# A change to a kernel

A Trainium2 kernel in raw Bass. Each change is traced through the code before it is run; then its result is given, and at the end why.

## The inputs

From the reference program:

~~~python
D_MODEL = 1024
BATCH = 1
SEQ = 512
DEPTH = 1
DEC_BATCH = 8
DEC_SEQ = 1
PAST_LEN = 256
PAGE_SIZE = 128
MIX_W = D_MODEL
GROUP_W = MIX_W // 4
POOL_W = GROUP_W
POOL_WINDOWS = (2, 4, 8, 16)
POOL_GROUP = POOL_W // len(POOL_WINDOWS)
POOL_KEEP = max(POOL_WINDOWS) - 1
RG_W = GROUP_W
RG_HEADS = 4
RG_BLOCK = RG_W // RG_HEADS
RG_CONV = 4
RG_C = 8.0
HEAD_DIM = 64
N_HEADS = GROUP_W // HEAD_DIM
N_KV = 2
GQA = N_HEADS // N_KV
CMP_BLOCK = 32
CMP_STRIDE = 16
SEL_BLOCK = 64
SEL_TOPK = 16
WINDOW = 512
Q_BLOCK = 128
SC_W = GROUP_W
SC_CONV = 3
N_GROUPS = 4
EXP_PER_GROUP = 8
N_EXPERTS = N_GROUPS * EXP_PER_GROUP
TOP_E = 2
D_EXPERT = 512
MOE_BLOCK = 128
EPS = 1e-6
SPLIT_SIZES = (POOL_W, RG_W, RG_W, N_HEADS * HEAD_DIM, 6 * N_KV * HEAD_DIM, 3 * N_HEADS, 3 * SC_W)
N_IN = sum(SPLIT_SIZES)
kernel_name = 'hymba_pool_rglru_nsa_shortconv_hmoe_step'
~~~

The reference program's inputs, by name, type and shape:

~~~text
x_prompt: float32 [1, 512, 1024]
x_sample: float32 [8, 1, 1024]
cache_nsa: float32 [1, 20, 128, 4, 2, 64]
state_win_kv: float32 [1, 8, 256, 2, 2, 64]
state_pool: float32 [1, 8, 15, 256]
state_rg_conv: float32 [1, 8, 3, 256]
state_rg_h: float32 [1, 8, 256]
state_sc_conv: float32 [1, 8, 2, 256]
page_table: int32 [8, 2]
norm_mix_g: float32 [1, 1024]
w_in: float32 [1, 1024, 2572]
pool_w: float32 [1, 4, 64, 64]
pool_scale: float32 [1, 256]
rg_conv_w: float32 [1, 4, 256]
rg_conv_b: float32 [1, 256]
rg_w_a: float32 [1, 4, 64, 64]
rg_b_a: float32 [1, 256]
rg_w_x: float32 [1, 4, 64, 64]
rg_b_x: float32 [1, 256]
rg_lambda: float32 [1, 256]
nsa_phi: float32 [1, 2, 2048, 64]
nsa_phi_b: float32 [1, 2, 64]
nsa_qk_g: float32 [1, 4, 64]
sc_conv_w: float32 [1, 3, 256]
sc_conv_b: float32 [1, 256]
mix_out_g: float32 [1, 1024]
w_out: float32 [1, 1024, 1024]
norm_ffn_g: float32 [1, 1024]
router_group_w: float32 [1, 1024, 4]
router_group_b: float32 [1, 4]
router_expert_w: float32 [1, 1024, 32]
router_expert_b: float32 [1, 32]
exp_w_gu: float32 [1, 32, 1024, 1024]
exp_w_down: float32 [1, 32, 512, 1024]
~~~

## The kernel

This version passes the check below. Parts that the changes do not touch are left out, as marked.

~~~python
import concourse.bass as bass
from concourse import mybir
from contextlib import ExitStack
F32 = mybir.dt.float32
BF16 = mybir.dt.bfloat16
I32 = mybir.dt.int32
U32 = mybir.dt.uint32
ALU = mybir.AluOpType
ACT = mybir.ActivationFunctionType
X_AXIS = mybir.AxisListType.X
D = 1024
SEQ = 512
NS = 8
T = SEQ + NS
HALF = T // 2
PAST = 256
PAGE = 128
GW = 256
HD = 64
NTILE = 5
KC = D // 128
# ... lines 22 to 24 left out
N_CMP_P = SEQ // 16
N_CMP_S = PAST // 16
N_CHUNK = N_CMP_P + NS * N_CMP_S
# ... lines 28 to 33 left out
EPS = 1e-6
# ... lines 35 to 39 left out
W_LAST = 256 + 12
NORM_STEP = 8
N_PAIR = 16
TILES = [4, 0, 1, 2, 3]
PROJ_TILES = [0, 4, 1, 2, 3]
PAGE_BUFS = 4
SAMPLES_AT = {1: (0,), 2: (1, 2), 3: (3, 4, 5), "end": (6, 7)}
ROWS = [128] * 4 + [NS]
COL = [0, 128, 256, 384, SEQ]
P_POOL_SCALE, P_CONV_W, P_CONV_B, P_BA, P_BX, P_LAM = 0, 2, 10, 12, 14, 16
P_SC_W, P_SC_B, P_OUT_G, P_PHI_B, P_QG, P_KCG, P_FFN_G, P_ROWS = 18, 24, 26, 34, 36, 37, 38, 46
def psum_jobs():
    jobs, turn = [], [0]
    def take(name, bank=None):
        if bank is None:
            bank = turn[0] % 6
            turn[0] += 1
        jobs.append((name, bank))
    def feature(g, halves=(0, 1)):
# ... lines 59 to 68 stand in the diff
        if i < 4:
            take(f"B{i}")
            take(f"C{i}")
        if i == 0:
            take("params")
            take("states")
        if last is not None:
            take(f"K{last}")
            if last < 4:
                take(f"R{last}")
        for b in SAMPLES_AT.get(i, ()):
# ... lines 80 to 85 stand in the diff
        take(f"sR{b}")
# ... lines 87 to 94 stand in the diff
    take("VT")
    take("cs")
# ... lines 97 to 99 left out
    feature("R")
# ... lines 101 to 119 left out
        for kv in range(2):
# ... lines 121 to 125 left out
        for kv in range(2):
# ... lines 127 to 155 left out
def layer_kernel(nc, a, o):
    jobs = psum_jobs()
    bank_of, turn_of, uses = {}, {}, [0] * 8
    for name, bank in jobs:
# ... lines 160 to 162 left out
    with ctx:
# ... lines 164 to 167 left out
        class Region:
            def __init__(self, name, floats):
                self.t, self.n, self.at = sb(name, [128, floats]), floats, 0
            def cut(self, floats, pattern=None, **dims):
                assert self.at + floats <= self.n, (self.at, floats, self.n)
                v = self.t[:, self.at:self.at + floats]
                self.at += floats
                return v.rearrange(pattern, **dims) if pattern else v
            def rewind(self, at=0):
                self.at = at
        reg_a = Region("reg_a", 12288)
        reg_b = Region("reg_b", 12288)
        reg_x = Region("reg_x", 5120)
        reg_h = Region("reg_h", 5120)
# ... lines 182 to 188 stand in the diff
        xn = reg_h.cut(5120, "p (t d) -> p t d", t=5)
        xnT = reg_b.cut(8 * T, "p (c t) -> p c t", c=8)
        w_slot = [reg_w.cut(2048, "p (c n) -> p c n", c=8) for _ in range(W_SLOTS)]
        w_last = reg_w.t[:, 6144:6144 + 8 * W_LAST].rearrange("p (c n) -> p c n", c=8)
        reg_h.rewind()
        rows = reg_h.cut(2560, "p (t f) -> p t f", t=5)
        win = reg_h.cut(1280, "p (t f) -> p t f", t=5)
# ... lines 196 to 209 stand in the diff
        vw_cache = reg_a.cut(2048, "p (b g f) -> p b g f", b=NS, g=2)
        smp_kT = [reg_a.cut(514, "p (r t) -> p r t", r=2) for _ in range(2)]
        reg_b.at = 6208
# ... lines 213 to 271 left out
        scale = reg_h.cut(20)
# ... lines 273 to 291 left out
        ident = small.cut(128)
        ones = small.cut(128)
# ... lines 294 to 304 left out
        params = small.cut(P_ROWS)
# ... lines 306 to 316 left out
        rt_w = small.cut(KC * 36, "p (c e) -> p c e", c=KC)
        rt_b = small.cut(36)
# ... lines 319 to 324 stand in the diff
        hrs = small.cut(40, "p (t h) -> p t h", t=5)
        gates = small.cut(60, "p (t h) -> p t h", t=5)
# ... lines 327 to 352 left out
        bank = [ctx.enter_context(nc.psum_tensor(f"bank{i}", [128, 512], F32)) for i in range(8)]
        x1_dram = nc.dram_tensor("ffn_in", [2 * T, D // 2], F32, kind="Internal").ap()
        x1_rows = x1_dram.rearrange("(t s) n -> t (s n)", s=2)
        bank_full = [sem(f"bank_full{i}") for i in range(8)]
        bank_read = [sem(f"bank_read{i}") for i in range(8)]
# ... lines 358 to 364 stand in the diff
            att_max att_pv cmp_max cmp_exp cmp_scaled yn_made yn_ss yn_rs yn_scaled sq_made nrm_made tails_made
            tails_stored x1_ss x1_asked x1_rs rtw_scaled x_reloaded yT_ready routed kc_squared yn_sq
# ... lines 367 to 373 stand in the diff
        smp_loaded = [sem(f"smp_loaded{i}") for i in range(PAGE_BUFS)]
        gu_loaded = [[sem(f"gu_loaded{i}_{part}") for part in range(GU_PARTS)] for i in range(3)]
        down_half_done = [sem("first_down_done"), S["down_done"]]
        gu_part_done = [sem(f"gu_part_done{part}") for part in range(GU_PARTS - 1)] + [S["gu_done"]]
        down_loaded = [[sem(f"down_loaded{i}_{half}") for half in range(2)] for i in range(3)]
        x_gathered = [sem(f"x_gathered{i}") for i in range(2)]
        y_scattered = [sem(f"y_scattered{i}") for i in range(2)]
        def claim(eng, job):
            if turn_of[job]:
                eng.wait_ge(bank_read[bank_of[job]], turn_of[job])
            return bank[bank_of[job]]
        def filled(ins, job):
            ins.then_inc(bank_full[bank_of[job]], 1)
        def taken(eng, job):
            eng.wait_ge(bank_full[bank_of[job]], turn_of[job] + 1)
            return bank[bank_of[job]]
        def copied(ins, job):
            ins.then_inc(bank_read[bank_of[job]], 1)
        def drained(eng, job):
            eng.wait_ge(bank_read[bank_of[job]], turn_of[job] + 1)
# ... lines 394 to 417 left out
        @block.sync
# ... lines 419 to 425 stand in the diff
                width = W_LAST if n == W_SLOTS - 1 else 256
# ... lines 427 to 434 left out
            for half in range(2):
                lo = 64 * half
                eng.dma_start(par_rows[P_PHI_B:P_PHI_B + 2, lo:lo + 64], a["nsa_phi_b"].rearrange("l c d -> (l c) d")).then_inc(S["par_loaded"], 16)
# ... lines 438 to 441 left out
            eng.dma_start(st_pool[:, :], a["state_pool"].rearrange("l b k c -> (l b k) c")).then_inc(S["states_loaded"], 16)
# ... lines 443 to 452 stand in the diff
                eng.dma_start(pool_w[lo:lo + 64, j, lo:lo + 64], a["pool_w"][0, k]).then_inc(S["blocks_loaded"], 16)
# ... lines 454 to 456 left out
            for b in range(NS):
                k = b % PAGE_BUFS
                if b >= PAGE_BUFS:
                    eng.wait_ge(bank_full[bank_of[f"sK{b - PAGE_BUFS}"]], turn_of[f"sK{b - PAGE_BUFS}"] + 1)
# ... lines 461 to 468 stand in the diff
            readers = ["A3", "A3", "B3", "C3", "FU11", "FX11"]
# ... lines 470 to 476 left out
            eng.dma_start(rt_b[:, 0:4], a["router_group_b"].rearrange("l d -> (l d)").partition_broadcast(128)).then_inc(S["rtw_loaded"], 16)
            eng.dma_start(rt_b[:, 4:36], a["router_expert_b"].rearrange("l d -> (l d)").partition_broadcast(128)).then_inc(S["rtw_loaded"], 16)
# ... lines 479 to 481 left out
            for h in range(4):
                eng.dma_start(ynsa[0:NS, 4, HD * h:HD * h + HD], smp_o2[h:32:4, :]).then_inc(S["smp_o_moved"], 16)
            eng.wait_ge(S["qk_normed"], NTILE)
            eng.dma_start(o["rows_p"].rearrange("l b (t p) c k d -> p (l b t) (c k d)", p=128), rows[:, 0:4, :]).then_inc(S["rows_stored"], 16)
            eng.dma_start(o["rows_s"].rearrange("l b t c k d -> (l b t) (c k d)"), rows[0:NS, 4, :]).then_inc(S["rows_stored"], 16)
            eng.dma_start(o["win_p"].rearrange("l b (t p) c k d -> p (l b t) (c k d)", p=128), win[:, 0:4, :]).then_inc(S["rows_stored"], 16)
            eng.dma_start(o["win_s"].rearrange("l b t c k d -> (l b) t (c k d)")[:, PAST - 1, :], win[0:NS, 4, :]).then_inc(S["rows_stored"], 16)
            eng.wait_ge(bank_full[bank_of["FB11"]], turn_of["FB11"] + 1)
            for half in range(2):
                src = a["w_out"].rearrange("l (c p) n -> p (l c) n", p=128)[:, :, 512 * half:512 * half + 512]
                eng.dma_start(w_out[half], src).then_inc(S["wout_loaded"], 16)
# ... lines 493 to 496 left out
            def load_gu(e, g, free=None, parts=range(GU_PARTS)):
                width = KC // GU_PARTS
                for part in parts:
# ... lines 500 to 502 left out
                    src = gu_dram[bass.ds(e, 1)].rearrange("e p s c n -> (e p) s c n")[:, lo // 4, lo % 4:lo % 4 + width, :]
                    eng.dma_start(gu_w[g][:, lo:lo + width, :], src).then_inc(gu_loaded[g][part], 16)
            def load_down(e, g, free=None):
                for half in range(2):
                    if free is not None:
                        eng.wait_ge(down_half_done[half], free)
                    src = down_dram[bass.ds(e, 1)].rearrange("e p s c n -> (e p) s c n")[:, half]
                    eng.dma_start(down_w[g][:, half], src).then_inc(down_loaded[g][half], 16)
# ... lines 511 to 519 left out
            eng.wait_ge(S["yn_sq"], NTILE)
# ... lines 521 to 543 left out
            eng.sem_inc(S["outputs_done"], 1)
# ... lines 545 to 548 left out
        def _(eng):
            link = chain_of(eng, "pool_chain")
            link(eng.memset(ident, 0.0))
            eng.affine_select(out=ident, in_=ident, compare_op=ALU.not_equal, fill=1.0, base=0, pattern=[[-1, 128]], channel_multiplier=1).then_inc(S["ident_made"], 1)
# ... lines 553 to 562 left out
            eng.sem_inc(S["blocks_zeroed"], 1)
# ... lines 564 to 593 left out
            eng.sem_inc(S["consts_made"], 1)
# ... lines 595 to 636 left out
            drained(eng, "params")
            eng.wait_ge(S["rtw_loaded"], 16 * 4)
            eng.tensor_tensor(rt_w, rt_w, params[:, P_FFN_G:P_FFN_G + 8].unsqueeze(2).to_broadcast([128, KC, 36]), ALU.mult).then_inc(S["rtw_scaled"], 1)
# ... lines 640 to 646 left out
            eng.wait_ge(S["ffn_in_stored"], 16 * NTILE)
            eng.wait_ge(S["x1_stored"], 16 * NTILE)
# ... lines 649 to 655 left out
            with eng.Fori(0, rounds) as r:
                n = N_EXP * r
                eng.wait_ge(S["idx_made"], r + 1)
                eng.sem_inc(S["gather_asked"], 1)
                gather(0)
                gather(1)
                for e in range(N_EXP):
                    if e + 2 < N_EXP:
                        eng.wait_ge(S["xe_turned"], n + e + 1)
                        eng.sem_inc(S["gather_asked"], 1)
                        gather(e + 2)
                    eng.wait_ge(S["y_copied"], n + e + 3)
                    eng.sem_inc(S["scatter_asked"], 1)
                    if e:
                        eng.wait_ge(y_scattered[(e - 1) % 2], 16 * N_EXP * r + 32 * ((e + 1) // 2))
                        eng.sem_inc(S["scatter_asked"], 1)
                    add_rows(e)
                for b in range(2):
                    eng.wait_ge(y_scattered[b], 16 * N_EXP * (r + 1))
                    eng.sem_inc(S["scatter_asked"], 1)
                eng.sem_inc(S["round_scattered"], 1)
        @block.scalar
# ... lines 678 to 691 stand in the diff
                    eng.wait_ge(bank_full[bank_of["xTb3"]], turn_of["xTb3"] + 1)
# ... lines 693 to 698 stand in the diff
                    copy(rows[0:NS, 4, 256:512], ps[64:64 + NS, 0:256])
# ... lines 700 to 712 stand in the diff
                if i == 4:
                    eng.wait_ge(S["params_made"], 1)
                v = ps[:, 0:4 * r].rearrange("p (g t) -> p g t", g=4)
                eng.activation(qT[:, :, c:c + r], v[:, 0:2, :], ACT.Copy, scale=qg_scaled)
# ... lines 717 to 726 stand in the diff
                    drained(eng, "K4")
                copy(smp_kT[b % 2][:, :, 256:257], kT[:, :, SEQ + b:SEQ + b + 1])
                ps = taken(eng, f"sK{b}")
                copied(copy(smp_kT[b % 2][:, :, 0:256], ps[:, :].rearrange("p (r t) -> p r t", r=2)), f"sK{b}")
            for n, i in enumerate(PROJ_TILES):
                kv_rows(n, i)
                if i == 0:
# ... lines 734 to 736 left out
                    eng.activation(sp[:, 1, :], sp[:, 0, :], ACT.Exp, scale=-1.0).then_inc(S["sp_exp"], 1)
# ... lines 738 to 743 left out
            eng.activation(gates[:, 0:4, :], gates[:, 0:4, :], ACT.Tanh, scale=0.5)
            eng.activation(gates[0:NS, 4, :], gates[0:NS, 4, :], ACT.Tanh, scale=0.5).then_inc(S["gates_tanh"], 1)
# ... lines 746 to 756 stand in the diff
                for j in range(2):
                    ps = taken(eng, f"F{g}{j}0")
# ... lines 759 to 768 left out
            eng.dma_start(o["win_s"].rearrange("l b t c k d -> (l b) t (c k d)")[:, 0:PAST - 1, :], win_state[:, 1:PAST, :]).then_inc(S["states_stored"], 16)
            features("U", u_ext, u_smp[:, :, :], POOL_KEEP)
            drained(eng, "FU11")
            eng.sem_inc(S["u_copied"], 1)
# ... lines 773 to 776 left out
            eng.sem_inc(S["f_copied"], 1)
# ... lines 778 to 793 left out
            eng.sem_inc(S["f_copied"], 1)
# ... lines 795 to 840 left out
            def square_outputs(made, tiles):
                eng.wait_ge(S["yn_made"], made)
                for i in tiles:
                    r = ROWS[i]
                    eng.activation(reg_a.t[0:r, sq_at[i]:sq_at[i] + GW], ynsa[0:r, i, :], ACT.Square, accum_out=yss[0:r, i:i + 1]).then_inc(S["yn_sq"], 1)
# ... lines 846 to 881 left out
            def square(n, half):
# ... lines 883 to 889 left out
                eng.activation(scratch, x1[0:r, i, at], ACT.Square, scale=1.0 / 32, accum_out=x1_sq[0:r, n, half:half + 1]).then_inc(S["x1_ss"], 1)
# ... lines 891 to 898 left out
            def store_rows(n):
# ... lines 900 to 902 left out
                eng.dma_start(y_rows, x1[0:r, i, :]).then_inc(S["x1_stored"], 16)
                eng.dma_start(x1_rows[COL[i]:COL[i] + r], x1[0:r, i, :]).then_inc(S["ffn_in_stored"], 16)
# ... lines 905 to 910 left out
            eng.wait_ge(S["x1_smp"], 1)
# ... lines 912 to 916 left out
            for n in range(1, NTILE):
                drained(eng, f"Y{TILES[n]}.0")
                square(n, 0)
            for n in range(1, NTILE):
                x1_turned(n, 0)
                drained(eng, f"Y{TILES[n]}.1")
# ... lines 923 to 930 left out
            eng.sem_inc(S["y_copied"], 2)
            def expert(e, n, b, reused=None):
                eng.wait_ge(S["gu_done"], n + 1)
                eng.activation(silu[b], bank[2 + b][:, 0:256], ACT.Silu, scale=slot_scale[:, 1, bass.ds(e, 1)]).then_inc(S["silu_done"], 1)
# ... lines 935 to 937 left out
                eng.activation(y_out[b], bank[6 + b][:, :], ACT.Copy, scale=slot_scale[:, 0, bass.ds(e, 1)]).then_inc(S["y_copied"], 1)
            with eng.Fori(0, rounds) as r:
                eng.wait_ge(S["round_open"], r + 1)
                eng.wait_ge(S["slot_gates_made"], r + 1)
# ... lines 942 to 947 left out
        def _(eng):
            def mm(out, lhsT, rhs, start, stop):
                return eng.matmul(out, lhsT, rhs, start=start, stop=stop, skip_group_check=True)
# ... lines 951 to 968 stand in the diff
                    for w in range(4):
                        weights = w_last if w == 3 else w_slot[w]
                        ins = mm(ps[32 * w:32 * w + NS, 0:weights.shape[2]], xnT[:, c, SEQ:T], weights[:, c, :], c == 0, c == KC - 1)
                filled(ins, "A4")
            def project(i):
                for name, slots in (("A", (0, 1)), ("B", (2,)), ("C", (3,))):
                    ps = claim(eng, f"{name}{i}")
                    for k, w in enumerate(slots):
# ... lines 977 to 983 left out
            def turn_qk(n):
                i = PROJ_TILES[n]
                r = ROWS[i]
                eng.wait_ge(S["qk_normed"], n + 1)
# ... lines 988 to 997 left out
            def sample_scores(b):
                drained(eng, f"sK{b}")
                for r, name in enumerate(("SS", "SW")):
                    ps = claim(eng, name) if b == 0 else bank[bank_of[name]]
                    ins = mm(ps[0:32, 0:257], q_masked[:, 32 * b:32 * b + 32], smp_kT[b % 2][:, r, :], b == 0, b == NS - 1)
# ... lines 1003 to 1008 left out
            def sample_keys(b):
# ... lines 1010 to 1017 stand in the diff
                    turn(ps[:, 128 * g:128 * g + 128], page_k[b % PAGE_BUFS][:, g, 256:384])
                for g in range(2):
                    ins = turn(ps[:, 256 + 128 * g:384 + 128 * g], win_k[b % PAGE_BUFS][:, g, :])
# ... lines 1021 to 1025 left out
            for n, i in enumerate(PROJ_TILES):
                if i == 4:
                    drained(eng, "xT4")
                    project_samples()
                else:
                    drained(eng, f"xTa{i}")
                    drained(eng, f"xTb{i}")
                    project(i)
                if i == 0:
                    eng.wait_ge(S["par_loaded"], 16 * PAR_DMAS)
                    filled(turn(claim(eng, "params")[:, 0:P_ROWS], par_rows), "params")
                    eng.wait_ge(S["states_loaded"], 16 * 4)
                    ps = claim(eng, "states")
                    for j in range(2):
                        turn(ps[:, 48 * j:48 * j + 48], st_rows[:, 128 * j:128 * j + 128])
                        ins = turn(ps[:, 96 + 120 * j:216 + 120 * j], st_pool[:, 128 * j:128 * j + 128])
                    filled(ins, "states")
                if n:
# ... lines 1044 to 1049 stand in the diff
            sample_scores(NS - 1)
# ... lines 1051 to 1064 stand in the diff
                for j in halves_of:
                    halves = [claim(eng, f"F{g}{j}{h}") for h in range(2)]
                    for c in range(KC):
                        w = w_slot[n % W_SLOTS][:, c, 128 * j:128 * j + 128]
                        for h in range(2):
# ... lines 1070 to 1075 stand in the diff
            features("X")
            eng.wait_ge(S["kc_made"], 1)
            ps = claim(eng, "VT")
            turn(ps[:, 0:128], kc_a[:, 0:128])
            filled(turn(ps[:, 128:256], vcT[:, 32:160]), "VT")
            ps = claim(eng, "cs")
            for b in range(NS):
                ins = mm(ps[0:32, 0:15], q_masked[:, 32 * b:32 * b + 32], kcT[:, 32 + 16 * b:47 + 16 * b], b == 0, b == NS - 1)
            filled(ins, "cs")
            ps2 = [claim(eng, f"cp{kv}") for kv in range(2)]
# ... lines 1086 to 1092 left out
            eng.wait_ge(S["gates_raw"], 1)
# ... lines 1094 to 1104 left out
            eng.wait_ge(S["vcache_loaded"], 16 * (2 * NS + 2))
# ... lines 1106 to 1158 left out
            def values(n):
# ... lines 1160 to 1166 left out
                src = (rows, 384) if br == 0 else (win, 128)
# ... lines 1168 to 1217 left out
            def turn_x1(n, k):
                i = TILES[n]
                r = ROWS[i]
                if i == 4:
                    eng.wait_ge(S["x1_smp"], 1)
# ... lines 1223 to 1264 left out
            for n in range(1, NTILE):
                drained(eng, f"NT{TILES[n]}")
# ... lines 1267 to 1282 left out
            def slot_table(made):
                eng.wait_ge(S["in_slot_made"], made)
                for m_ in range(10):
                    ins = mm(bank[0][:, 0:64], in_slot[:, m_ // 2, m_ % 2, :], ids[:, m_ // 2, m_ % 2].rearrange("p f e -> p (f e)"), m_ == 0, m_ == 9)
                ins.then_inc(S["table_made"], 1)
            def gate_table():
                eng.wait_ge(S["gates_made"], 1)
                for m_ in range(10):
                    ins = mm(bank[0][:, 64:256], in_slot[:, m_ // 2, m_ % 2, :], scale_ids[:, m_ // 2, m_ % 2].rearrange("p f e -> p (f e)"), m_ == 0, m_ == 9)
# ... lines 1292 to 1298 stand in the diff
                ins.then_inc(S["xe_turned"], 1)
            for b in range(8):
# ... lines 1301 to 1340 left out
                    expert(N_EXP * r + e, e % 2, g, 16 * USES[g] * r + 16 * (e // 3) + 16, 256 * r + 16 * ((e + 1) // 2) + 16 if e + 1 < N_EXP else None)
        @block.vector
# ... lines 1343 to 1360 stand in the diff
                drained(eng, "params")
                eng.wait_ge(S["consts_made"], 1)
                ts(half_b, params[:, P_BA:P_BA + 4], 0.5, None, ALU.mult)
                lam = params[:, P_LAM:P_LAM + 2]
                ts(sp[:, 1, :], lam, -1.0, None, ALU.mult)
                link(ts(qg_scaled, params[:, P_QG:P_QG + 1], HD ** -0.5, None, ALU.mult))
                tt(sp[:, 0, :], lam, sp[:, 1, :], ALU.max).then_inc(S["sp_exp_asked"], 1)
                for k, win_len in enumerate((2, 4, 8, 16)):
# ... lines 1369 to 1388 left out
                eng.sem_inc(S["params_made"], 1)
            eng.wait_ge(S["kg_loaded"], 16)
            for n, i in enumerate(PROJ_TILES):
# ... lines 1392 to 1394 left out
                if i < 4:
                    drained(eng, f"C{i}")
                drained(eng, f"A{i}")
# ... lines 1398 to 1401 left out
                ts(hss[0:r, i, :], hss[0:r, i, :], 1.0 / HD, EPS, ALU.mult, ALU.add).then_inc(S["hss_made"], 1)
                eng.wait_ge(S["hrs_made"], n + 1)
# ... lines 1404 to 1409 left out
                ins.then_inc(S["qk_normed"], 1)
                if n == 0:
                    parameters()
                if n == 2:
                    drained(eng, "K4")
                    for kv in range(2):
                        lo = 64 * kv
                        for g in range(2):
                            first = 2 * kv + g
# ... lines 1419 to 1436 stand in the diff
            link(eng.reciprocal(kc_sq, kc_sq))
            link(stt(kcT, kcT, params[:, P_KCG:P_KCG + 1], kc_sq, ALU.mult, ALU.mult))
            eng.tensor_copy(kc_a[:, 0:128].rearrange("p (h c) -> p h c", h=4), vcT[:, 0:32].unsqueeze(1).to_broadcast([128, 4, 32])).then_inc(S["kc_made"], 1)
# ... lines 1440 to 1460 left out
            tt(cmp_s, cmp_s, cmp_mx.unsqueeze(2).to_broadcast([128, 16, 32]), ALU.subtract).then_inc(S["cmp_max"], 1)
# ... lines 1462 to 1486 left out
            tt(cmp_s, cmp_s, cmp_w.unsqueeze(2).to_broadcast([128, 16, 32]), ALU.mult).then_inc(S["cmp_scaled"], 1)
# ... lines 1488 to 1490 left out
            eng.sem_inc(S["u_copied"], 1)
# ... lines 1492 to 1501 left out
            eng.sem_inc(S["smp_o_made"], 1)
# ... lines 1503 to 1519 left out
            eng.sem_inc(S["pool_pad"], 1)
            eng.wait_ge(S["f_copied"], 1)
            xc, u, a_, sq = m[1], m[4], m[2], m[0]
            def conv(j, out, ext, new, keep, w_at, b_at, old_at):
                taps = keep + 1
                w = [params[:, w_at + 2 * k + j:w_at + 2 * k + j + 1] for k in range(taps)]
                bias = params[:, b_at + j:b_at + j + 1]
# ... lines 1527 to 1529 left out
                for k in range(1, taps):
                    stt(out[:, j, 0:SEQ], ext[:, j, k:k + SEQ], w[k], out[:, j, 0:SEQ], ALU.mult, ALU.add)
                    src = old[:, :, k] if k < keep else new[:, j, :]
                    link(stt(out[:, j, SEQ:T], src, w[k], out[:, j, SEQ:T], ALU.mult, ALU.add))
            def short_conv(j):
# ... lines 1535 to 1541 left out
                if j == 1:
                    eng.sem_inc(S["sc_z"], 1)
# ... lines 1544 to 1546 left out
            eng.sem_inc(S["conv_made"], 1)
# ... lines 1548 to 1563 left out
            eng.sem_inc(S["h_made"], 1)
            drained(eng, "FR11")
            link(tt(yT[:, 2:4, :], h, g_buf, ALU.mult))
            eng.sem_inc(S["h_made"], 1)
# ... lines 1568 to 1574 left out
            eng.sem_inc(S["sc_b"], 1)
# ... lines 1576 to 1599 left out
            for step in range(N_PAIR + 3):
# ... lines 1601 to 1616 left out
                if step == NORM_STEP + 4:
                    eng.wait_ge(S["nrm_made"], 3)
                    for g, first in ((0, 0), (1, 2), (2, 6)):
                        rs = m[4 + g // 2][:, g % 2, :]
                        for j in range(2):
                            gain = params[:, P_OUT_G + first + j:P_OUT_G + first + j + 1]
# ... lines 1623 to 1626 left out
                if step == N_PAIR - 2:
                    eng.wait_ge(S["smp_o_moved"], 16 * 4)
                    eng.sem_inc(S["yn_made"], 2)
                if step == N_PAIR:
                    eng.wait_ge(S["yn_sq"], 4)
                    ts(yss[0:NS, 4:5], yss[0:NS, 4:5], 1.0 / GW, EPS, ALU.mult, ALU.add)
                    ts(yss[:, 0:3], yss[:, 0:3], 1.0 / GW, EPS, ALU.mult, ALU.add).then_inc(S["yn_ss"], 1)
# ... lines 1634 to 1638 left out
            eng.sem_inc(S["yn_made"], 1)
            eng.wait_ge(S["yn_sq"], NTILE)
            ts(yss[:, 3:4], yss[:, 3:4], 1.0 / GW, EPS, ALU.mult, ALU.add).then_inc(S["yn_ss"], 1)
# ... lines 1642 to 1655 left out
            def ask_rstd(n):
                r = ROWS[TILES[n]]
                eng.wait_ge(S["x1_ss"], 6 + n if n else 2)
                ts(sumsq[0:r, n:n + 1], x1_sq[0:r, n, 0:1], x1_sq[0:r, n, 1:2], EPS, ALU.add, ALU.add).then_inc(S["x1_asked"], 1)
# ... lines 1660 to 1721 left out
            def find_slots(at, g):
                lo, m_ = g[0], len(g)
                tt(in_slot[:, lo:lo + m_].rearrange("p t k s -> p (t k) s"), cap_iota.unsqueeze(1).to_broadcast([128, 2 * m_, 2 * CAP]),
                   at[:, lo:lo + m_].rearrange("p t k -> p (t k)").unsqueeze(2).to_broadcast([128, 2 * m_, 2 * CAP]), ALU.is_equal).then_inc(S["in_slot_made"], 1)
            drained(eng, "Y4.0")
            tt(x1[0:NS, 4, :], x1[0:NS, 4, :], y_smp, ALU.add).then_inc(S["x1_smp"], 1)
# ... lines 1728 to 1751 left out
            def rows_of_slots(rows_at, made, steps):
# ... lines 1753 to 1756 left out
                stt(slot_v[:, 0], tile, 128.0, slot_no, ALU.mult, ALU.add).then_inc(S["idx_steps"], 1)
# ... lines 1758 to 1762 left out
                stt(slot_no, slot_v[:, 0], 2.0, slot_no, ALU.mult, ALU.add).then_inc(S["idx_steps"], 1)
# ... lines 1764 to 1777 left out
            eng.sem_inc(S["idx_made"], 1)
# ... lines 1779 to 1796 left out
            ins.then_inc(S["gates_made"], 1)
            rounds = eng.value_load(n_rounds[0:1, 0:1], min_val=1, max_val=ROUNDS)
            eng.sem_inc(S["round_open"], 1)
            def copy_xe(n, b):
                eng.wait_ge(S["xe_turned"], n + 1)
                tt(xe[b], bank[1][:, :].rearrange("p (c s n) -> p c s n", c=4, s=2), gain_x.rearrange("p s c -> p c s").unsqueeze(3).to_broadcast([128, 4, 2, CAP]), ALU.mult).then_inc(S["xe_made"], 1)
# ... lines 1803 to 1809 left out
            with eng.Fori(0, rounds) as r:
                n = N_EXP * r
                copy_xe(n, 0)
                eng.wait_ge(S["gates_tabled"], r + 1)
                eng.tensor_reduce(slot_scale, bank[0][:, 64:256].rearrange("p (x f e) -> p x e f", x=2, f=3), X_AXIS, ALU.add).then_inc(S["slot_gates_made"], 1)
# ... lines 1815 to 1825 left out
                eng.sem_inc(S["round_open"], 1)
# ... lines 1827 to 1839 left out
    arrays, ins, outs = {}, {}, {}
# ... lines 1841 to 1843 left out
        ins[name] = nc.dram_tensor(f"in_{name}", arr.shape, mybir.dt.from_np(arr.dtype), kind="ExternalInput").ap()
# ... lines 1845 to 1849 left out
~~~

## The check

Each version is built for the chip and then run in the instruction-level simulator with its race detector on. The run must end, and the outputs must be finite and agree with the reference within bounds. A version can fail by a data race, a semaphore race, a deadlock, NaN or inf, wrong values, a read of memory that it has not written, or a refusal by the build. The simulator fills memory that was never written with NaN and refuses most reads of bytes that still belong to an earlier tile.

## Change 1, to the kernel above

~~~diff
--- before.py
+++ after.py
@@ -59,10 +59,11 @@
         for j in halves:
             take(f"F{g}{j}0")
             take(f"F{g}{j}1")
-    take("xT4")
+    take("gain")
     for i in range(4):
         take(f"xTa{i}")
         take(f"xTb{i}")
+    take("xT4")
     last = None
     for i in PROJ_TILES:
         take(f"A{i}")
@@ -80,6 +81,7 @@
             take(f"sR{b}")
             take(f"sK{b}")
         last = i
+    take("RS")
     take("K3")
     take("R3")
     for b in SAMPLES_AT["end"]:
@@ -87,8 +89,8 @@
         take(f"sK{b}")
     take("SS", 6)
     take("SW", 7)
-    for n in ("CK0", "CK1", "CV0", "CV1"):
-        take(n)
+    take("CK")
+    take("CV")
     feature("U")
     take("CN")
     feature("X")
@@ -182,7 +184,7 @@
         reg_y = Region("reg_y", 4352)
         reg_w = Region("reg_w", 8288)
         reg_q = Region("reg_q", 2080)
-        small = Region("small", 2399)
+        small = Region("small", 2407)
         gu_w = [r.t[:, 0:8192].rearrange("p (c n) -> p c n", c=8) for r in (reg_a, reg_b, reg_w)]
         down_w = [r.t[:, at:at + 4096].rearrange("p (s c n) -> p s c n", s=2, c=2) for r, at in ((reg_a, 8192), (reg_b, 8192), (reg_h, 0))]
         x_in = reg_x.cut(5120, "p (t d) -> p t d", t=5)
@@ -196,14 +198,16 @@
         ynsa = reg_h.cut(1280, "p (t f) -> p t f", t=5)
         qT = reg_q.cut(2 * T, "p (g t) -> p g t", g=2)
         kT = reg_q.cut(2 * T, "p (r t) -> p r t", r=2)
-        raw = reg_x.t[:, :].rearrange("p (c t) -> p c t", c=2)
-        gain_mix = reg_y.cut(D)
+        raw = reg_x.t[:, :].rearrange("p (c k t) -> p c k t", c=2, k=2)
+        gain_rows = reg_y.cut(128)[0:KC]
+        root_diag = reg_y.cut(512, "p (t n) -> p t n", t=4)
         par_rows = reg_y.cut(128)[0:P_ROWS]
         st_rows = reg_y.cut(GW)[0:48]
         st_pool = reg_y.cut(GW)[0:120]
         qn_buf = [reg_b.t[:, 4160 + 512 * k:4672 + 512 * k] for k in range(2)]
         sq_buf = [reg_b.t[:, 5184 + 512 * k:5696 + 512 * k] for k in range(2)]
-        phi = reg_a.cut(4096, "p (c j h n) -> p c j h n", c=2, j=16, h=2)
+        phi = reg_a.cut(2048, "p (c j h n) -> p c j h n", c=2, j=8, h=2)
+        reg_a.at = 4096
         page_k = [reg_a.cut(768, "p (g f) -> p g f", g=2) for _ in range(PAGE_BUFS // 2)]
         win_k = [reg_a.cut(256, "p (g f) -> p g f", g=2) for _ in range(PAGE_BUFS // 2)]
         vs_cache = reg_a.cut(2048, "p (b g f) -> p b g f", b=NS, g=2)
@@ -319,6 +323,7 @@
         kg = small.cut(128, "p (r d) -> p r d", r=2)
         sumsq = small.cut(8)
         x1_sq = small.cut(10, "p (t h) -> p t h", t=5)
+        gain_col = small.cut(KC)
         gain_x = small.cut(8, "p (s c) -> p s c", s=2)
         rstd = small.cut(8)
         hss = small.cut(40, "p (t h) -> p t h", t=5)
@@ -358,7 +363,7 @@
         names = """par_loaded gain_loaded gainf_loaded states_loaded blocks_loaded phi_loaded pages_loaded
             kg_loaded wout_loaded rtw_loaded
             vcache_loaded consts_made vector_chain pool_chain
-            xsq_done rstd_asked rstd_made xn_made hss_made hrs_made qk_normed gates_tanh gates_raw
+            xsq_done rstd_asked rstd_made xn_made root_spread hss_made hrs_made qk_normed gates_tanh gates_raw
             rows_stored states_stored params_made sp_exp_asked sp_exp sample_scores q_masked_made
             kc_copied kc_sum kc_made smax_made sp_scaled smp_o_made smp_o_moved
             u_copied pool_pad pool_d f_copied conv_made rg_t2 rg_sqrt h_made sc_z sc_b
@@ -367,7 +372,7 @@
             rt_d rt_exp mask_made rounds_made
             xe_turned xe_made gu_done silu_done hid_made xt_turned hT_made down_done y_copied
             ffn_in_stored in_slot_made table_made idx_steps idx_made next_at scatter_asked gather_asked round_scattered round_open
-            gates_made gates_tabled xe_arrived slot_gates_made x1_stored outputs_done ident_made blocks_zeroed x1_smp""".split()
+            gates_made gates_tabled slot_gates_made x1_stored outputs_done ident_made blocks_zeroed x1_smp""".split()
         S = {n: sem(n) for n in names}
         x_loaded = [sem(f"x_loaded{i}") for i in range(NTILE)]
         w_loaded = [sem(f"w_loaded{i}") for i in range(W_SLOTS)]
@@ -419,7 +424,7 @@
         def _(sp_eng):
             eng = sp_eng
             eng.dma_start(x_in[0:NS, 4, :], xs_dram).then_inc(x_loaded[4], 16)
-            eng.dma_start(gain_mix, a["norm_mix_g"].rearrange("l d -> (l d)").partition_broadcast(128)).then_inc(S["gain_loaded"], 16)
+            eng.dma_start(gain_rows, a["norm_mix_g"].rearrange("l (c p) -> (l c) p", p=128)).then_inc(S["gain_loaded"], 16)
             for i in range(4):
                 eng.dma_start(x_in[:, i, :], x_dram[:, i, :]).then_inc(x_loaded[i], 16)
             for n, off in enumerate(W_CHUNKS[:W_SLOTS]):
@@ -443,10 +448,10 @@
             eng.dma_start(kg[:, :, :], a["nsa_qk_g"].rearrange("l r d -> (l r) d")[2:4].partition_broadcast(128)).then_inc(S["kg_loaded"], 16)
             eng.dma_start(pages[:, :], a["page_table"].rearrange("b n -> (b n)").unsqueeze(0)).then_inc(S["pages_loaded"], 16)
             for c in range(2):
-                for kv in range(2):
+                for odd in range(2):
                     for half in range(2):
-                        src = a["nsa_phi"].rearrange("l c (h j d) n -> d (l c h) j n", h=2, d=HD)[:, 2 * c + half]
-                        eng.dma_start(phi[64 * kv:64 * kv + 64, c, :, kv ^ half, :], src).then_inc(S["phi_loaded"], 16)
+                        src = a["nsa_phi"][0, c].rearrange("(h j o d) n -> h o d j n", h=2, o=2, d=HD)[half, odd]
+                        eng.dma_start(phi[64 * odd:64 * odd + 64, c, :, half, :], src).then_inc(S["phi_loaded"], 16)
             eng.wait_ge(S["blocks_zeroed"], 1)
             for k in range(4):
                 lo, j = 64 * (k % 2), k // 2
@@ -461,8 +466,9 @@
                 for g in range(2):
                     page = eng.value_load(pages[0:1, 2 * b + g:2 * b + g + 1], min_val=0, max_val=cache.shape[0] // PAGE - 1)
                     rows_of_page = cache[bass.ds(page * PAGE, PAGE)]
-                    eng.dma_start(page_k[k][:, g, :], rows_of_page[:, 0:384]).then_inc(smp_loaded[k], 16)
-                    eng.dma_start(vs_cache[:, b, g, :], rows_of_page[:, 384:512]).then_inc(S["vcache_loaded"], 16)
+                    pairs = rows_of_page.rearrange("(m o) f -> m o f", o=2)
+                    eng.dma_start(page_k[k][64 * g:64 * g + 64, :, :], pairs[:, :, 0:384]).then_inc(smp_loaded[k], 16)
+                    eng.dma_start(vs_cache[64 * g:64 * g + 64, b, :, :], pairs[:, :, 384:512]).then_inc(S["vcache_loaded"], 16)
                 eng.dma_start(win_k[k][:, :, :], win_state[b].rearrange("(g p) f -> p g f", p=128)[:, :, 0:128]).then_inc(smp_loaded[k], 16)
             eng.dma_start(vw_cache[:, :, 0, :], win_state[:, 0:128, 128:256].rearrange("b p f -> p b f")).then_inc(S["vcache_loaded"], 16)
             eng.dma_start(vw_cache[:, :, 1, :], win_state[:, 128:256, 128:256].rearrange("b p f -> p b f")).then_inc(S["vcache_loaded"], 16)
@@ -678,14 +684,17 @@
         def _(eng):
             def copy(out, in_):
                 return eng.activation(out, in_, ACT.Copy)
-            for i in TILES:
+            def square_tile(i):
                 eng.wait_ge(x_loaded[i], 16)
                 eng.activation(xn[0:ROWS[i], i, :], x_in[0:ROWS[i], i, :], ACT.Square, accum_out=sumsq[0:ROWS[i], i:i + 1]).then_inc(S["xsq_done"], 1)
-            ps = taken(eng, "xT4")
-            copied(copy(xnT[:, :, SEQ:T], ps[:, 0:64].rearrange("p (c t) -> p c t", c=8)), "xT4")
+            square_tile(4)
+            drained(eng, "gain")
             for i in range(4):
                 ps = taken(eng, f"xTa{i}")
-                copied(copy(xnT[:, 0:4, COL[i]:COL[i] + 128], ps[:, :].rearrange("p (c t) -> p c t", c=4)), f"xTa{i}")
+                for c in range(4):
+                    ins = eng.activation(xnT[:, c, COL[i]:COL[i] + 128], ps[:, 128 * c:128 * c + 128], ACT.Copy, scale=gain_col[:, c:c + 1])
+                copied(ins, f"xTa{i}")
+                square_tile(i)
             def kv_rows(n, i):
                 r = ROWS[i]
                 if n == 0:
@@ -693,6 +702,8 @@
                 if n >= 2:
                     eng.wait_ge(bank_full[bank_of[f"K{PROJ_TILES[n - 2]}"]], turn_of[f"K{PROJ_TILES[n - 2]}"] + 1)
                 ps = taken(eng, f"A{i}")
+                eng.wait_ge(S["rstd_made"], NTILE)
+                root = rstd[0:r, i:i + 1]
                 if i == 4:
                     copy(qn_buf[n % 2][0:NS, 0:256], ps[0:NS, 0:256])
                     copy(rows[0:NS, 4, 0:256], ps[32:32 + NS, 0:256])
@@ -700,13 +711,13 @@
                     copy(gates[0:NS, 4, :], ps[96:96 + NS, 256:W_LAST])
                     copied(copy(win[0:NS, 4, :], ps[96:96 + NS, 0:256]), "A4")
                     return
-                copy(qn_buf[n % 2][0:r, 0:256], ps[0:r, 0:256])
-                copied(copy(rows[0:r, i, 0:256], ps[0:r, 256:512]), f"A{i}")
+                eng.activation(qn_buf[n % 2][0:r, 0:256], ps[0:r, 0:256], ACT.Copy, scale=root)
+                copied(eng.activation(rows[0:r, i, 0:256], ps[0:r, 256:512], ACT.Copy, scale=root), f"A{i}")
                 ps = taken(eng, f"B{i}")
-                copied(copy(rows[0:r, i, 256:512], ps[0:r, 0:256]), f"B{i}")
+                copied(eng.activation(rows[0:r, i, 256:512], ps[0:r, 0:256], ACT.Copy, scale=root), f"B{i}")
                 ps = taken(eng, f"C{i}")
-                copy(gates[0:r, i, :], ps[0:r, 256:W_LAST])
-                copied(copy(win[0:r, i, :], ps[0:r, 0:256]), f"C{i}")
+                eng.activation(gates[0:r, i, :], ps[0:r, 256:W_LAST], ACT.Copy, scale=root)
+                copied(eng.activation(win[0:r, i, :], ps[0:r, 0:256], ACT.Copy, scale=root), f"C{i}")
             def feature_qk(i):
                 r, c = ROWS[i], COL[i]
                 ps = taken(eng, f"K{i}")
@@ -717,10 +728,15 @@
                 copied(copy(kT[:, :, c:c + r], v[:, 2:4, :]), f"K{i}")
                 if i < 4:
                     ps = taken(eng, f"R{i}")
-                    copied(copy(raw[:, :, c:c + r], ps[:, 0:256].rearrange("p (g t) -> p g t", g=2)), f"R{i}")
+                    for kv in range(2):
+                        by_pair = ps[64 * kv:64 * kv + 64, 0:256].rearrange("p (c t o) -> p c t o", c=2, o=2)
+                        for odd in range(2):
+                            ins = copy(raw[64 * odd:64 * odd + 64, :, kv, c // 2:c // 2 + 64], by_pair[:, :, :, odd])
+                    copied(ins, f"R{i}")
             def sample_keys(b):
                 ps = taken(eng, f"sR{b}")
-                copied(copy(raw[:, :, SEQ + PAST * b:SEQ + PAST * (b + 1)], ps[:, :].rearrange("p (c t) -> p c t", c=2)), f"sR{b}")
+                first = (SEQ + PAST * b) // 2
+                copied(copy(raw[:, :, :, first:first + 128], ps[:, :].rearrange("p (c k t) -> p c k t", c=2, k=2)), f"sR{b}")
                 if b >= 2:
                     eng.wait_ge(S["sample_scores"], b - 1)
                 if b == 0:
@@ -746,11 +762,12 @@
             for b in SAMPLES_AT["end"]:
                 sample_keys(b)
             for comp, (name, out) in enumerate((("CK", kc_a), ("CV", vcT))):
+                ps = taken(eng, name)
                 for kv in range(2):
                     lo = 64 * kv
                     other = 64 - lo
-                    ps = taken(eng, f"{name}{kv}")
-                    eng.activation(out[lo:lo + 64, 0:N_CHUNK - 1], ps[other:other + 64, 1:N_CHUNK], ACT.Identity, bias=params[lo:lo + 64, P_PHI_B + comp:P_PHI_B + comp + 1]).then_inc(S["kc_copied"], 1)
+                    first = N_CHUNK * kv + 1 - kv
+                    eng.activation(out[lo:lo + 64, 0:N_CHUNK - 1], ps[other:other + 64, first:first + N_CHUNK - 1], ACT.Identity, bias=params[lo:lo + 64, P_PHI_B + comp:P_PHI_B + comp + 1]).then_inc(S["kc_copied"], 1)
             eng.wait_ge(S["kc_sum"], 1)
             eng.activation(kc_sq, kcT, ACT.Square).then_inc(S["kc_squared"], 1)
             def features(g, out_p, out_s, pad, func=ACT.Copy):
@@ -951,18 +968,20 @@
             def turn(out, in_):
                 return eng.transpose(out, in_, ident[0:in_.shape[0], 0:in_.shape[0]])
             eng.wait_ge(S["ident_made"], 1)
+            eng.wait_ge(S["gain_loaded"], 16)
+            filled(turn(claim(eng, "gain")[:, 0:KC], gain_rows), "gain")
+            for i in range(4):
+                eng.wait_ge(x_loaded[i], 16)
+                for k, name in enumerate(("xTa", "xTb")):
+                    ps = claim(eng, f"{name}{i}")
+                    for c in range(4):
+                        ins = turn(ps[:, 128 * c:128 * c + 128], x_in[:, i, 512 * k + 128 * c:512 * k + 128 * c + 128])
+                    filled(ins, f"{name}{i}")
             eng.wait_ge(S["xn_made"], 1)
             ps = claim(eng, "xT4")
             for c in range(KC):
                 ins = turn(ps[:, 8 * c:8 * c + 8], xn[0:NS, 4, 128 * c:128 * c + 128])
             filled(ins, "xT4")
-            for i in range(4):
-                eng.wait_ge(S["xn_made"], i + 2)
-                for k, name in enumerate(("xTa", "xTb")):
-                    ps = claim(eng, f"{name}{i}")
-                    for c in range(4):
-                        ins = turn(ps[:, 128 * c:128 * c + 128], xn[:, i, 512 * k + 128 * c:512 * k + 128 * c + 128])
-                    filled(ins, f"{name}{i}")
             def project_samples():
                 ps = claim(eng, "A4")
                 for c in range(KC):
@@ -1010,8 +1029,10 @@
                 eng.wait_ge(smp_loaded[b % PAGE_BUFS], 48 * (b // PAGE_BUFS + 1))
                 ps = claim(eng, f"sR{b}")
                 for c in range(2):
-                    for g in range(2):
-                        ins = turn(ps[:, 256 * c + 128 * g:256 * c + 128 * g + 128], page_k[b % PAGE_BUFS][:, g, 128 * c:128 * c + 128])
+                    for kv in range(2):
+                        at = 128 * c + 64 * kv
+                        for odd in range(2):
+                            ins = mm(ps[64 * odd:64 * odd + 64, 2 * at:2 * at + 128], page_k[b % PAGE_BUFS][:, odd, at:at + 64], ident, True, True)
                 filled(ins, f"sR{b}")
                 ps = claim(eng, f"sK{b}")
                 for g in range(2):
@@ -1044,6 +1065,11 @@
                     turn_qk(n - 1)
                 for b in SAMPLES_AT.get(i, ()):
                     sample_keys(b)
+            eng.wait_ge(S["root_spread"], 1)
+            ps = claim(eng, "RS")
+            for i in range(4):
+                ins = mm(ps[:, 128 * i:128 * i + 128], ones, root_diag[:, i, :], True, True)
+            filled(ins, "RS")
             turn_qk(4)
             for b in SAMPLES_AT["end"]:
                 sample_keys(b)
@@ -1051,14 +1077,11 @@
             eng.wait_ge(S["phi_loaded"], 16 * 8)
             drained(eng, f"sR{NS - 1}")
             for comp, name in enumerate(("CK", "CV")):
-                ps2 = [claim(eng, f"{name}{kv}") for kv in range(2)]
-                for j in range(16):
-                    for kv in range(2):
-                        lo = 64 * kv
-                        src = raw[lo:lo + 64, comp, :].rearrange("p (n s) -> p n s", s=16)[:, :, j]
-                        ins = mm(ps2[kv][:, 0:N_CHUNK], phi[lo:lo + 64, comp, j].rearrange("p h n -> p (h n)"), src, j == 0, j == 15)
-                        if j == 15:
-                            filled(ins, f"{name}{kv}")
+                ps = claim(eng, name)
+                for j in range(8):
+                    src = raw[:, comp].rearrange("p k (n s) -> p k n s", s=8)[:, :, :, j]
+                    ins = mm(ps[:, 0:2 * N_CHUNK].rearrange("p (k n) -> p k n", k=2), phi[:, comp, j].rearrange("p h n -> p (h n)"), src, j == 0, j == 7)
+                filled(ins, name)
             def features(g, halves_of=(0, 1)):
                 n = 4 + "UXRZCB".index(g)
                 eng.wait_ge(w_loaded[n % W_SLOTS], 16 * (n // W_SLOTS + 1))
@@ -1070,6 +1093,7 @@
                             ins = mm(halves[h][:, 0:HALF], w, xnT[:, c, HALF * h:HALF * (h + 1)], c == 0, c == KC - 1)
                             if c == KC - 1:
                                 filled(ins, f"F{g}{j}{h}")
+            drained(eng, "RS")
             features("U")
             eng.wait_ge(S["kc_squared"], 1)
             filled(mm(claim(eng, "CN")[:, 0:N_CHUNK], block_ones, kc_sq, True, True), "CN")
@@ -1292,7 +1316,7 @@
                 ins.then_inc(S["gates_tabled"], 1)
             def turn_tokens(b, gathered):
                 eng.wait_ge(x_gathered[b], gathered)
-                eng.sem_inc(S["xe_arrived"], 1)
+                eng.sem_inc(S["gather_asked"], 1)
                 by_channel = xe_rows[b].rearrange("n (p c) -> n c p", c=4)
                 for c in range(4):
                     ins = turn(bank[1][:, 128 * c:128 * c + 128], by_channel[:, c, :])
@@ -1343,18 +1367,27 @@
         def _(eng):
             link = chain_of(eng, "vector_chain")
             tt, ts, stt = eng.tensor_tensor, eng.tensor_scalar, eng.scalar_tensor_tensor
-            eng.wait_ge(S["gain_loaded"], 16)
-            for n, i in enumerate(TILES):
-                r = ROWS[i]
+            def ask_root(n):
+                r = ROWS[TILES[n]]
                 eng.wait_ge(S["xsq_done"], n + 1)
-                ts(sumsq[0:r, i:i + 1], sumsq[0:r, i:i + 1], 1.0 / D, EPS, ALU.mult, ALU.add).then_inc(S["rstd_asked"], 1)
-            for n, i in enumerate(TILES):
-                r = ROWS[i]
-                eng.wait_ge(S["rstd_made"], n + 1)
-                stt(xn[0:r, i, :], x_in[0:r, i, :], rstd[0:r, i:i + 1], gain_mix[0:r, :], ALU.mult, ALU.mult).then_inc(S["xn_made"], 1)
+                ts(sumsq[0:r, TILES[n]:TILES[n] + 1], sumsq[0:r, TILES[n]:TILES[n] + 1], 1.0 / D, EPS, ALU.mult, ALU.add).then_inc(S["rstd_asked"], 1)
+            ps = taken(eng, "gain")
+            copied(eng.tensor_copy(gain_col, ps[:, 0:KC]), "gain")
+            ask_root(0)
+            drained(eng, "gain")
             for i in range(4):
                 ps = taken(eng, f"xTb{i}")
-                copied(eng.tensor_copy(xnT[:, 4:8, COL[i]:COL[i] + 128], ps[:, :].rearrange("p (c t) -> p c t", c=4)), f"xTb{i}")
+                copied(tt(xnT[:, 4:8, COL[i]:COL[i] + 128], ps[:, :].rearrange("p (c t) -> p c t", c=4), gain_col[:, 4:8].unsqueeze(2).to_broadcast([128, 4, 128]), ALU.mult), f"xTb{i}")
+                ask_root(i + 1)
+                if i == 1:
+                    eng.wait_ge(S["rstd_made"], 1)
+                    ts(xn[0:NS, 4, :], x_in[0:NS, 4, :], rstd[0:NS, 4:5], None, ALU.mult).then_inc(S["xn_made"], 1)
+            ps = taken(eng, "xT4")
+            copied(tt(xnT[:, :, SEQ:T], ps[:, 0:64].rearrange("p (c t) -> p c t", c=8), gain_col.unsqueeze(2).to_broadcast([128, KC, NS]), ALU.mult), "xT4")
+            eng.wait_ge(S["rstd_made"], NTILE)
+            for i in range(4):
+                ins = ts(root_diag[:, i, :], ident, rstd[:, i:i + 1], None, ALU.mult)
+            ins.then_inc(S["root_spread"], 1)
             def parameters():
                 ps = taken(eng, "params")
                 copied(eng.tensor_copy(params, ps[:, 0:P_ROWS]), "params")
@@ -1419,18 +1452,21 @@
                             dst = q_masked[lo:lo + 64, first:first + 36 * (NS - 1) + 1:36]
                             ins = eng.tensor_copy(dst, qT[lo:lo + 64, g, SEQ:T])
                     ins.then_inc(S["q_masked_made"], 1)
+            ps = taken(eng, "RS")
+            copied(tt(xnT[:, :, 0:SEQ], xnT[:, :, 0:SEQ], ps[:, :].unsqueeze(1).to_broadcast([128, KC, SEQ]), ALU.mult), "RS")
             eng.wait_ge(S["gates_tanh"], 1)
             ts(gates[0:NS, 4, :], gates[0:NS, 4, :], 0.5, 0.5, ALU.mult, ALU.add)
             ts(gates[:, 0:4, :], gates[:, 0:4, :], 0.5, 0.5, ALU.mult, ALU.add).then_inc(S["gates_raw"], 1)
             eng.memset(kcT[:, N_CHUNK - 1:N_CHUNK], 0.0)
             eng.memset(vcT[:, N_CHUNK - 1:N_CHUNK], 0.0)
             for comp, (name, first, out) in enumerate((("CK", kc_a, kcT), ("CV", vcT, vcT))):
+                ps = taken(eng, name)
                 for kv in range(2):
-                    lo = 64 * kv
+                    lo, at = 64 * kv, (N_CHUNK + 1) * kv
                     eng.wait_ge(S["kc_copied"], 2 * comp + kv + 1)
-                    ps = taken(eng, f"{name}{kv}")
-                    copied(tt(out[lo:lo + 64, 0:N_CHUNK - 1], first[lo:lo + 64, 0:N_CHUNK - 1], ps[lo:lo + 64, 0:N_CHUNK - 1], ALU.add), f"{name}{kv}")
-                    drained(eng, f"{name}{kv}")
+                    ins = tt(out[lo:lo + 64, 0:N_CHUNK - 1], first[lo:lo + 64, 0:N_CHUNK - 1], ps[lo:lo + 64, at:at + N_CHUNK - 1], ALU.add)
+                copied(ins, name)
+                drained(eng, name)
                 if comp == 0:
                     eng.sem_inc(S["kc_sum"], 1)
             drained(eng, "CN")
~~~

### Trace

1. Hunks in order.
- Jobs: "gain" first, "xT4" after the xTa/xTb jobs, new "RS", CK0/CK1/CV0/CV1 merged into "CK", "CV".
- `small` +8 floats for `gain_col`; `raw` gains a k axis; `gain_rows`, `root_diag` in reg_y; `phi` halved, `reg_a.at = 4096`.
- Semaphores: `root_spread` added, `xe_arrived` removed.
- Sync: gain as 8 rows, phi as (h j o d), pages as row pairs.
- Scalar: squares interleaved with scaled xTa copies; `root` scale in `kv_rows`; raw split by parity; CK/CV from one bank.
- PE: gain transpose, transposes of `x_in`, sR by matmul, RS matmuls, 8-step CK/CV, `drained(eng, "RS")`, `gather_asked` increment.
- Vector: `ask_root`, gain products, `root_diag`, RS scaling, CK/CV adds.

2. Banks and space. gain 0, xTa0 1, xTb0 2, xTa1 3, xTb1 4, xTa2 5, xTb2 0, xTa3 1, xTb3 2, xT4 3. reg_y: 128+512+128+256+256 = 1280, below the old 1664. `small` grows 32 bytes per partition. CK spans 2×160 = 320 columns, inside a bank. reg_a offsets after 4096 are unchanged.

3. Does the opening deadlock? PE fills gain, then xTa0..xTa2 on fresh banks. xTb2 claims bank 0, released by Vector's gain copy. xTa3 needs Scalar's xTa0 copy, xTb3 Vector's xTb0 copy. Scalar's order of squares is 4,0,1,2,3, matching TILES, so `xsq_done` counts agree with `ask_root(n)`. Vector at i == 1 waits `rstd_made >= 1` after three asks. Its producer is left out. xT4 claims bank 3 after xTa1. No cycle among printed lines.

4. `gain_col` readers. Scalar has `drained(eng, "gain")`, Vector the same before its first product. Transposing [8,128] gives column c = gain[128c+p], matching xnT chunk c. Both closed by the drain.

5. Square scratch against `xn`. Scalar writes `xn[:, i]` as scratch. Tile 4 scratch precedes Vector's real write through `xsq_done` ≥ 1. Scratch of tiles 0..3 aliases rows/win/ynsa; rows and win are written later by Scalar itself behind `rstd_made >= NTILE`, which follows all asks. `rows[:,0]` lies in floats 0..511; `xn[:,4]` at 4096..5119 falls in `ynsa`, written far later.

6. Are `x_in` readers finished before `raw` overwrites reg_x? The first raw write follows `taken R0`, a PE job after every x_in transpose. Scalar's squares precede `rstd_made` 5. Vector's read of `x_in[0:NS,4]` increments `xn_made`, which PE waits on before xT4 and so before R0. Ordered.

7. xnT scaling in place by RS. Readers of `xnT[:,:,0:SEQ]` are `project(i)` matmuls, all issued before the RS matmuls; the Trainium skill, "PSUM — Partial Sum Buffer", states that matmuls complete in program order, so `taken(eng, "RS")` covers them. Writers: Scalar's xTa copies and Vector's xTb products were drained by PE before each `project`. Value: ones.T @ diag gives column 128i+n = rstd[n,i] on every partition, the token scale. `ones` is written in left-out lines; Vector's `consts_made` wait in `parameters()` precedes `params_made`, and PE waits reach that only through left-out lines. `features` wait by `drained(eng, "RS")`. `ident` reaches Vector's `root_diag` through PE's `ident_made` wait and bank_full.

8. Does RS close a cycle? PE order: RS, `turn_qk(4)`, K3, R3, samples 6, 7. Vector's RS read follows its loop, whose last trip increments `qk_normed` to 5. Later jobs K3, R3, sR6, sK6, sR7 take five further banks; sK7 returns to the RS bank and claims after Vector's read, which needs only PE's RS fill and Scalar's C3/A3 copies. A3, B3, C3 are filled before RS. No cycle. The four `start=True` matmuls write disjoint columns with no accumulation.

9. reg_y reuse of `root_diag` bytes: later users are left out; the PE read ends before the features, and the bytes were formerly `gain_mix`. The old `gain_mix` reads ended earlier, but feature outputs come only after `drained RS`.

10. Raw layout, prompt. raw[p = 64·odd+d, c, kv, m] holds token 2m+odd; t extent 5120/4 = 1280 = (512+2048)/2. R bank: partition 64kv+d, columns (c, token); `(c t o)` splits token = 2t+o. Tile 3: columns 192..255. Consistent.

11. Raw layout, samples. `page_k[64g+m', o, f]` holds past token 128g+2m'+o, so partition index m = 64g+m' is the pair. The matmul gives out[64·odd+d, 2·at+m], at = 128c+64kv, so column 256c+128kv+m, matching `(c k t)`. b = 7: first = (512+1792)/2 = 1152, end 1280. All four quadrants written. DMA counts per sample remain 3×16 = 48.

12. phi and CK. Row index = ((h·8+j)·2+o)·64+d gives token position 16h+2j+o. src for step j: pair 8n+j, token 16n+2j+odd. Output partition 64h+n, column 160k+chunk. Needed: h=0 at chunk n plus h=1 at chunk n+1. kv=0: Scalar reads partitions 64.., first = 1 (h=1, n+1); Vector partitions 0.., at = 0. kv=1: Scalar partitions 0.., first = 160 (h=0, n); Vector partitions 64.., at = 161, end 320. Correct. Bank sharing: Scalar's kv=1 read touches partitions 0..63 while Vector's kv=0 read, released by `kc_copied` ≥ 1, also reads partitions 0..63 of the same bank. Scalar's second activation has no wait on Vector, Vector's first add none on it.

13. Following step 12. The Trainium skill, "PSUM — Partial Sum Buffer", states that two engines on one bank and quadrant collide, reads against reads and disjoint columns included. Before, Scalar's kv=1 read used another bank, and on each bank Vector followed Scalar by `kc_copied`. Now Scalar reads CK[0:64, 160:319] right after incrementing `kc_copied` to 1, exactly when Vector reads CK[0:64, 0:159]. Nothing printed orders them. Whether the race detector counts read against read is not stated.

14. Selected keys order. The sK transposes take `page_k[:, g, 256:384]`, now g = parity: column 128·o+m is token 2m+o. `vs_cache[m, b, o]` has the same permutation, so scores and values agree provided selection masks are uniform; five blocks against top 16 select all. The mask lines are left out.

15. `gather_asked` from PE. The semaphore now gets increments from Pool and PE. No printed line waits on it; Pool's increments follow waits and look like markers. Waiters, if any, are left out.

16. Weighing. Values trace correct throughout. The unordered Scalar and Vector reads of bank CK on partitions 0..63, repeated for CV, is a bank conflict on every schedule as far as ordering goes, and it comes before the merged `gather_asked` increments, which are only a possible semaphore race. The forecast is a reported PSUM bank conflict, with a pass likely if paired reads go unflagged.

Verdict before the run: it fails with a data race (chance of passing: 42 in 100).

### Result

The version failed with a data race.

~~~text
PsumBankConflict: PSUM bank conflict (core 0): DVE READ(bank3) and the earlier Activation READ(bank3) both use PSUM bank 3, partitions 0-31, and nothing orders them: the earlier instruction is Activation instruction #102 and engine DVE is only synchronized with Activation instructions through #101.
Prior Instruction I-1814 : ACT Activation out=[dt.float32@reg_b_set+794866:[[12288, 64], [1, 159]]] in=[dt.float32@bank3_set+160:[[512, 64], [1, 159]], dt.float32@small_set+155026:[[2407, 64], [1, 1]], 1, 0] func=ActivationFunctionType.Identity  update:S[kc_copied]++1
Current Instruction I-4415 : DVE TensorTensor wait:S[kc_copied]>=1 out=[dt.float32@reg_b_set+8594:[[12288, 64], [1, 159]]] in=[dt.float32@reg_b_set+8434:[[12288, 64], [1, 159]], dt.float32@bank3_set:[[512, 64], [1, 159]]] op=AluOpType.add 
~~~

## Trying a fix

Step 13 found it: the Activation read at bank3+160 into `kc_a` is the kv=1 half (#102), while the DVE add at bank3 waits only `kc_copied` >= 1 (#101). Vector must wait for both reads; CV repeats the slip through the same line.

~~~diff
--- before.py
+++ after.py
@@ -1464,5 +1464,5 @@
                 for kv in range(2):
                     lo, at = 64 * kv, (N_CHUNK + 1) * kv
-                    eng.wait_ge(S["kc_copied"], 2 * comp + kv + 1)
+                    eng.wait_ge(S["kc_copied"], 2 * comp + 2)
                     ins = tt(out[lo:lo + 64, 0:N_CHUNK - 1], first[lo:lo + 64, 0:N_CHUNK - 1], ps[lo:lo + 64, at:at + N_CHUNK - 1], ALU.add)
                 copied(ins, name)
~~~

Waiting for counts 2 and 4 puts both Scalar reads of CK, then of CV, before Vector's first add on that bank. Scalar's second read needs only the same PE fill, so no cycle arises; its later increments follow the counted ones on one engine. No count or space changes. The main risk is a fault the conflict hid, such as the shared `gather_asked` increments or the regrouped keys, which makes a pass likely but not certain. Chance of passing: 77 in 100.

The patched version passed the check.

The run confirms that no unordered pair on bank CK or CV is left in the simulator; the patched version was not run on a chip. The patch cures the fault: each first add now waits for both Scalar reads of its bank. It gives up the overlap of Vector's `kv = 0` add with Scalar's `kv = 1` read, which was the conflict itself. The same wait at `kv = 1` is then redundant. The try's "No count or space changes" holds for the increments and the space only: the awaited count at `kv = 0` rises from 1 to 2 for CK and from 3 to 4 for CV.

## Why change 1 failed

The deciding rule is in the Trainium skill, "PSUM — Partial Sum Buffer": two engines that access one bank and quadrant at the same time collide, even with two reads on disjoint columns.

The per-`kv` wait was enough before the change, because each `kv` had its own bank with one Scalar read.

A chip would be harmed if the reads overlap (not run): that page reports status 1004 and mostly wrong data for colliding readers.

The trace in hindsight. Steps 12 and 13 decided it. Step 13's doubt is settled: the detector flags read against read.

Step 8 is false in "needs only PE's RS fill and Scalar's C3/A3 copies": Vector's last trip also waits for `hrs_made` ≥ 5, whose producer is left out.

Step 7 is false in "PE waits reach that only through left-out lines": Vector calls `parameters()`, with its `consts_made` wait, at `n == 0` and raises `qk_normed` to 2 on the next trip, and PE's `turn_qk(1)` waits for that count before the RS matmuls.

Step 15's `gather_asked` increment from PE stands in the patched version too, and the simulator did not flag it.

Steps 3 (`rstd_made` producer), 5 (writers of `ynsa`), 7 (`ones`), 9, 14 (masks) and 15 rested on left-out lines.

To carry over. When two PSUM jobs are merged into one bank, list every TensorE, ScalarE and VectorE access by bank and quadrant, and check that each cross-engine pair on one bank and quadrant is ordered, reads on disjoint columns included. A wait count kept from the per-bank version may cover only the first of the other engine's reads.
